# A change to a kernel

A Trainium2 kernel in raw Bass for eight cores. Each change is traced through the code before it is run; then its result is given, and at the end why.

## The inputs

From the reference program:

~~~python
D_MODEL = 2048
BATCH = 4
SEQ = 8192
DEPTH = 1
DEC_BATCH = 32
DEC_SEQ = 16
PAST_LEN = 2048
CHUNK = 64
N_LEFT_CHUNKS = 8
KV_WINDOW = N_LEFT_CHUNKS * CHUNK
BAND = KV_WINDOW + CHUNK
D_ATTN = D_MODEL // 2
N_HEADS_A = 8
HEAD_DIM = D_ATTN // N_HEADS_A
MAX_REL = 256
D_SGU = D_MODEL // 2
N_GROUPS_B = 8
GROUP_DIM_B = D_SGU // N_GROUPS_B
SGU_CHUNK = 128
D_FF = 5632
CONV_W = 3
EPS = 1e-6
SPLITS = (D_ATTN, 2 * D_ATTN, 3 * D_ATTN, 3 * D_ATTN + D_SGU, 3 * D_ATTN + 2 * D_SGU,
          3 * D_ATTN + 2 * D_SGU + D_MODEL)
D_IN = 3 * D_ATTN + 2 * D_SGU + 2 * D_MODEL
kernel_name = "hybrid_chunk_attn_sgu_convffn_step"
def setup_inputs(seed: int = 0) -> dict:
    key = jax.random.key(seed)
    ks = jax.random.split(key, 24)
    f32 = jnp.float32
    nrm = lambda k, shape, scale: jax.random.normal(k, shape, f32) * scale
    L = min(KV_WINDOW, PAST_LEN)
    return {
        "x_prompt": nrm(ks[0], (BATCH, SEQ, D_MODEL), 1.0),
        "x_sample": nrm(ks[1], (DEC_BATCH, DEC_SEQ, D_MODEL), 1.0),
        "cache_k": nrm(ks[2], (DEPTH, DEC_BATCH, L, N_HEADS_A, HEAD_DIM), 1.0),
        "cache_v": nrm(ks[3], (DEPTH, DEC_BATCH, L, N_HEADS_A, HEAD_DIM), 1.0),
        "cache_ffn_conv": nrm(ks[4], (DEPTH, DEC_BATCH, CONV_W - 1, 2 * D_FF), 1.0),
        "norm_mix_g": 1.0 + nrm(ks[5], (DEPTH, D_MODEL), 0.02),
        "w_in": nrm(ks[6], (DEPTH, D_MODEL, D_IN), D_MODEL ** -0.5),
        "rel_bias": nrm(ks[7], (DEPTH, N_HEADS_A, 2 * MAX_REL + 1), 0.5),
        "sgu_norm_g": 1.0 + nrm(ks[8], (DEPTH, D_SGU), 0.02),
        "w_s": nrm(ks[9], (DEPTH, N_GROUPS_B, SGU_CHUNK, SGU_CHUNK), SGU_CHUNK ** -0.5),
        "b_s": 1.0 + nrm(ks[10], (DEPTH, N_GROUPS_B, SGU_CHUNK), 0.1),
        "w_branch_a": nrm(ks[11], (DEPTH, D_ATTN, D_MODEL), D_ATTN ** -0.5),
        "w_branch_b": nrm(ks[12], (DEPTH, D_SGU, D_MODEL), D_SGU ** -0.5),
        "w_out": nrm(ks[13], (DEPTH, D_MODEL, D_MODEL), D_MODEL ** -0.5),
        "norm_ffn_g": 1.0 + nrm(ks[14], (DEPTH, D_MODEL), 0.02),
        "w_up": nrm(ks[15], (DEPTH, D_MODEL, 2 * D_FF), D_MODEL ** -0.5),
        "conv_w": nrm(ks[16], (DEPTH, CONV_W, 2 * D_FF), CONV_W ** -0.5),
        "conv_b": nrm(ks[17], (DEPTH, 2 * D_FF), 0.01),
        "w_down": nrm(ks[18], (DEPTH, D_FF, D_MODEL), D_FF ** -0.5),
        "norm_final_g": 1.0 + nrm(ks[19], (D_MODEL,), 0.02),
    }
~~~

## The kernel

This version passes the check below. Parts that the changes do not touch are left out, as marked.

~~~python
import numpy as np
import concourse.bass as bass
import concourse.mybir as mybir
from concourse.bass_utils import run_bass_kernel_spmd
F32 = mybir.dt.float32
BF16 = mybir.dt.bfloat16
AF = mybir.ActivationFunctionType
ALU = mybir.AluOpType
D = 2048
DIN = 9216
DFF = 5632
NH = 8
HALO = 576
NTOK = 4096
NSB = 64
NEXT = NSB + 2
WIDE = 512 + NEXT
NBLK = 144
BLOCKS = []
EPS = 1e-6
NEG = -30000.0
class _Op:
    __slots__ = ("eng", "fn", "idx", "deps", "signal", "sig_val", "dma_key", "dma_val", "waits", "gid", "total")
class Sched:
# ... lines 25 to 34 left out
        op.eng = eng
# ... lines 36 to 40 left out
        op.total = False
# ... lines 42 to 80 left out
    def op(self, eng, fn, reads=(), writes=()):
        return self._add(eng, fn, reads, writes)
    def dma(self, eng, out, in_, reads=(), writes=(), sem=None, total=False):
        self._dma_building = True
        op = self._add(eng, lambda e, out=out, in_=in_: e.dma_start(out=out, in_=in_), reads, writes)
        self._dma_building = False
        op.dma_key = sem
        op.total = total
        c = self.dma_cnt.get(sem, 0) + 1
        self.dma_cnt[sem] = c
        op.dma_val = 16 * c
        return op
    def finish(self, same_eng_dist=4):
# ... lines 94 to 114 left out
        for e in self.ENGS:
# ... lines 116 to 122 left out
            eng_sem[e] = nc.alloc_semaphore(f"s_{e}")
            print(f"[sched] {e}: {len(self.ops[e])} ops, {cnt} signals", flush=True)
        dma_sem = {k: nc.alloc_semaphore(f"d_{i}") for i, k in enumerate(self.dma_cnt)}
        print(f"[sched] {len(dma_sem)} dma sems", flush=True)
        for e in self.ENGS:
            waited = {}
            for op in self.ops[e]:
                req = {}
                for d in op.deps:
                    if d.dma_key is not None:
                        key = ("d", d.dma_key)
                        sem = dma_sem[d.dma_key]
                        val = d.dma_val
                    else:
                        key = ("e", d.eng)
                        sem = eng_sem[d.eng]
                        val = d.sig_val
                    if val > req.get(key, (None, 0))[1]:
                        req[key] = (sem, val)
                w = []
                for key, (sem, val) in req.items():
                    if val > waited.get(key, 0):
                        waited[key] = val
                        w.append((sem, val))
# ... lines 147 to 149 left out
        def run(e, eng):
            es = eng_sem[e]
            for op in self.ops[e]:
                for sem, val in op.waits:
                    eng.wait_ge(sem, val)
# ... lines 155 to 159 left out
            if e == "sp":
                for sem, val in final_waits:
                    eng.wait_ge(sem, val)
# ... lines 163 to 177 left out
    def tensor(self, name, shape, dt, off):
        return self.nc.alloc_sbuf_tensor_at(name, list(shape), dt, offset=self.base + off)
    def span(self, key, off, nb):
        assert 0 <= off and off + nb <= self.nbytes, (self.name, key, off, nb)
        self.cuts |= {off, off + nb}
        self.spans[key] = (off, off + nb)
    def keys(self, key):
        if self.marks is None:
            self.marks = sorted(self.cuts)
            self.memo = {}
        if key not in self.memo:
            a, b = self.spans[key]
            self.memo[key] = [(self.name, m) for m in self.marks if a <= m < b]
        return self.memo[key]
def build(n_main=8, do_ext=True):
    nc = bass.Bass("TRN2", target_bir_lowering=False)
    S = Sched(nc)
    BLOCKS.clear()
    def din(name, shape, dt=F32):
        return nc.dram_tensor(name, list(shape), dt, kind="ExternalInput").ap()
    def dout(name, shape):
        return nc.dram_tensor(name, list(shape), F32, kind="ExternalOutput").ap()
    def dscr(name, shape, dt=BF16):
        return nc.dram_tensor(name, list(shape), dt, kind="Internal").ap()
    xT_d = din("xT", [D, HALO + NTOK])
# ... lines 203 to 206 left out
    wblk_d = din("wblk", [NBLK, 128, 4096])
# ... lines 208 to 218 left out
    wscr = dscr("wscr", [NBLK, 128, 4096])
    tb_s = dscr("tb_s", [128, NH * 640], F32)
# ... lines 221 to 226 left out
    nvbs_d = dout("nvbs", [64, 1024])
# ... lines 228 to 230 left out
    RX = Region(nc, "RX", 32768)
# ... lines 232 to 234 left out
    xnH = RX.tensor("xnH_sb", [128, 16, HALO], BF16, 0)
# ... lines 236 to 239 left out
    VC = RX.tensor("VC_sb", [128, 4, 1024], BF16, 8192)
# ... lines 241 to 257 left out
    wbd = RX.tensor("wbd_sb", [128, NH, 64], BF16, o)
    RX.span("wbd", o, 1024)
    o += 1024
    pbN = RX.tensor("pbN_sb", [128, 512], BF16, o)
    RX.span("pbN", o, 1024)
# ... lines 263 to 268 stand in the diff
    for s_ in range(32):
        RA.span(("act", s_), ACTB * s_, ACTB)
    hst = RA.tensor("hst_sb", [128, 16, HALO], F32, 0)
    for k in range(16):
        RA.span(("hst", k), HALO * 4 * k, HALO * 4)
    OV = 24 * ACTB
    xst = RA.tensor("xst_sb", [128, 4, 512], F32, OV)
    for s_ in range(4):
# ... lines 277 to 281 left out
    for s_ in range(4):
        RA.span(("hx", s_), OV + 6912 + 288 * s_, 288)
        RA.span(("tas", s_), OV + 8064 + 256 * s_, 256)
    RT = Region(nc, "RT", 20608)
    TB = RT.tensor("TB_sb", [128, NH, 640], F32, 0)
# ... lines 287 to 298 left out
    tmpf = sb("tmpf_sb", [128, NTMP, 514], F32)
    NPB = 3
    pbf = sb("pbf_sb", [128, NPB, 512], BF16)
    NWB = 5
    wbuf = sb("wbuf_sb", [128, NWB, 4096], BF16)
# ... lines 304 to 308 left out
    onesb = sb("onesb_sb", [128, 128], BF16)
    honesb = sb("honesb_sb", [128, 128], BF16)
    onesD = sb("onesD_sb", [128, 128], BF16)
    hist = sb("hist_sb", [128, 88, 2], F32)
    cols = sb("cols_sb", [128, 64], F32)
    print("[build] sbuf bytes remaining", nc.sbuf_bytes_remaining, flush=True)
    ps = [nc.alloc_psum_tensor(f"ps{i}", [128, 512], F32) for i in range(8)]
    st = {"mm": 0, "tmp": 0, "pb": 0, "wb": 0, "ev": 0, "hx": 0, "col": 0, "su": 0}
    resv = set()
    def next_mm():
        while True:
            i = st["mm"] % 8
            st["mm"] += 1
            if i not in resv:
                return i
# ... lines 324 to 327 left out
    def next_pb():
        i = st["pb"] % NPB
        st["pb"] += 1
        return i
# ... lines 332 to 338 left out
    def A(s):
        return RA.keys(("act", s))
    def pk(b):
        return [("ps", b)]
    TBK = [RT.keys(("TB", h)) for h in range(NH)]
    TBALL = sum(TBK, [])
    def mm(b, out, lhsT, rhs, start, stop, reads, skip=False):
        S.op("pe", lambda e: e.matmul(out, lhsT, rhs, start=start, stop=stop, skip_group_check=skip),
# ... lines 347 to 367 stand in the diff
            scr_idx[rk] = len(scr_idx)
            assert scr_idx[rk] < NBLK
# ... lines 370 to 383 stand in the diff
        S.dma("sp", dst, src, reads=(), writes=keys, sem=("setup", st["su"]))
    for k in range(16):
        S.dma("sp", xT[:, k, :], xT_d[k * 128:(k + 1) * 128, HALO:HALO + 512], reads=(), writes=X(k), sem=("x", k))
    S.dma("sp", xTe[:], xe_d, reads=(), writes=sum([XE(k) for k in range(16)], []), sem="xe")
    setup_load(gcols[:], gcols_d, ["gcols"])
    for k in range(16):
        S.dma("sp", hst[:, k, :], xT_d[k * 128:(k + 1) * 128, 0:HALO], reads=(), writes=RA.keys(("hst", k)), sem=("hst", k))
# ... lines 391 to 396 left out
    def rkeys(c0, n):
        return [("rinv", v) for v in (False, True) if (c0 + n > 512 if v else c0 < 512)]
    class Stats:
        def __init__(self, sets, lag=2):
# ... lines 401 to 409 left out
        def chunk(self, si, src, keys, eng):
            c0, n = self.sets[si]
            p = next_pb()
            if eng == "act":
                S.op("act", lambda e: e.activation(pbf[:, p, 0:n], src, AF.Square), reads=keys, writes=[("pb", p)])
            else:
                S.op("dve", lambda e: e.tensor_tensor(pbf[:, p, 0:n], src, src, ALU.mult), reads=keys, writes=[("pb", p)])
            self.pend.append((si, p, n))
            while len(self.pend) > self.lag:
                self._mm()
# ... lines 420 to 467 left out
    S.dma("sp", tb_s, TB[:].rearrange("p h m -> p (h m)"), reads=TBALL, writes=["tb_s"], sem="tbst")
# ... lines 469 to 471 left out
    for g in range(NH):
        t = 4 + (g % 2)
        S.dma("sp", tmpf[:, t, 0:128], wsT_d[g], reads=(), writes=[("tmpf", t)], sem=("tmpf", t))
# ... lines 475 to 480 left out
    for s_ in range(4):
        S.dma("sp", wbd[16 * s_:16 * s_ + 16, :, 16 * s_:16 * s_ + 16], wsT[0:16, :, 0:16], reads=["wsT"] + KWBD,
              writes=[("wbdl", s_)], sem="wbdl", total=True)
# ... lines 484 to 497 left out
    def fm_group(nk, lhs_of, wkeys, rhs_of, rhs_keys, sets):
        banks = [next_mm() for _ in sets]
# ... lines 500 to 503 left out
    def xn_rhs(k, c0, n):
        return xn[:, k, c0:c0 + n]
    def xn_keys(k):
        return [("xn", k)]
    def act_rhs(slot_of):
# ... lines 509 to 515 stand in the diff
        for hf in range(2):
            b = next_mm()
            for k in range(16):
                wv, wk = wl[2 * hf + k // 8]
                mm(b, ps[b][0:nt, 0:512], lhs_of(k), wv[:, k % 8, :], k == 0, k == 15, wk + lhs_keys(k))
            t = next_tmp()
            ts.append(t)
            S.op("act", lambda e, b=b, t=t: e.activation(tmpf[0:nt, t, 0:512], ps[b][0:nt, 0:512], AF.Gelu),
                 reads=pk(b), writes=[("tmpf", t)])
            p = next_pb()
            S.op("dve", lambda e, t=t, p=p, hf=hf: e.scalar_tensor_tensor(
                pbf[0:nt, p, 0:512], tmpf[0:nt, t, 0:512], 1.0, tmpf[0:nt, t, 0:512], ALU.mult, ALU.mult,
                accum_out=cols[0:nt, c + hf:c + hf + 1]),
# ... lines 529 to 538 stand in the diff
                 reads=[("tmpf", t), ("cols", c + 3)], writes=dkeys(hf))
        if out_dram is not None:
            for hf in range(2):
                t = ts[hf]
                tg = next_tmp()
                S.dma("sp", tmpf[0:64, tg, 0:512], gsgu_d[hf * 512:hf * 512 + 512].partition_broadcast(64), reads=(),
                      writes=[("tmpf", tg)], sem=("tmpf", tg))
                S.op("dve", lambda e, t=t, tg=tg: e.scalar_tensor_tensor(tmpf[0:64, t, 0:512], tmpf[0:64, t, 0:512],
                                                                        cols[0:64, c + 3:c + 4], tmpf[0:64, tg, 0:512],
                                                                        ALU.mult, ALU.mult),
                     reads=[("tmpf", t), ("tmpf", tg), ("cols", c + 3)], writes=[("tmpf", t)])
                S.dma("act", out_dram[:, hf * 512:hf * 512 + 512], tmpf[0:64, t, 0:512], reads=[("tmpf", t)], writes=(),
                      sem=("tmpf", t))
# ... lines 552 to 563 stand in the diff
            for cc in range(2):
                c = c2 + cc
                banks = fm_group(16, lambda k: wv[:, k, cc * 128:(cc + 1) * 128], wk, xn_rhs, xn_keys, sets)
                for b, (c0, n) in zip(banks, sets):
                    S.op("act", lambda e, b=b, c0=c0, n=n, c=c: e.activation(act[:, 8 + c, c0:c0 + n], ps[b][:, 0:n], AF.Gelu),
                         reads=pk(b), writes=A(8 + c))
    def sgu_stage(first):
        for g in range(NH):
            b = next_mm()
            for j in range(4):
                mm(b, ps[b][:, j * 128:(j + 1) * 128], act[:, 16 + 2 * j + g // 4, (g % 4) * 128:(g % 4 + 1) * 128],
                   wsT[:, g, :], True, True, A(16 + 2 * j + g // 4) + ["wsT"])
            t = next_tmp()
            S.op("dve", lambda e, g=g, b=b, t=t: e.scalar_tensor_tensor(
                tmpf[:, t, 0:512].rearrange("p (j i) -> p j i", i=128), ps[b][:, 0:512].rearrange("p (j i) -> p j i", i=128),
                gcols[:, 48 + g:49 + g], BS[:, g, :].unsqueeze(1).to_broadcast([128, 4, 128]), ALU.mult, ALU.add),
                reads=pk(b) + ["BS", "gcols"], writes=[("tmpf", t)])
            S.op("dve", lambda e, g=g, t=t: e.tensor_tensor(act[:, 8 + g, 0:512], tmpf[:, t, 0:512], act[:, 8 + g, 0:512], ALU.mult),
                 reads=[("tmpf", t)] + A(8 + g), writes=A(8 + g))
            if first:
                b = next_mm()
                sl = slice((g % 4) * 128, (g % 4 + 1) * 128)
                mm(b, ps[b][:, 0:64], act[0:64, 24 + g // 4, sl], wbd[0:64, g, :], True, True,
                   A(24 + g // 4) + KWBD + [("wbdl", q) for q in range(4)])
                mm(b, ps[b][:, 64:66], act[:, 26 + g // 4, sl], wsT[:, g, 126:128], True, True, A(26 + g // 4) + ["wsT"])
                t = next_tmp()
                S.op("dve", lambda e, g=g, b=b, t=t: e.scalar_tensor_tensor(
                    tmpf[:, t, 0:64].rearrange("p (s i) -> p s i", i=16), ps[b][:, 0:64].rearrange("p (s i) -> p s i", i=16),
                    gcols[:, 48 + g:49 + g], BS[:, g, 0:16].unsqueeze(1).to_broadcast([128, 4, 16]), ALU.mult, ALU.add),
                    reads=pk(b) + ["BS", "gcols"], writes=[("tmpf", t)])
                S.op("dve", lambda e, g=g, b=b, t=t: e.scalar_tensor_tensor(
                    tmpf[:, t, 64:66], ps[b][:, 64:66], gcols[:, 48 + g:49 + g], BS[:, g, 126:128], ALU.mult, ALU.add),
                    reads=pk(b) + ["BS", "gcols"], writes=[("tmpf", t)])
                S.op("dve", lambda e, g=g, t=t: e.tensor_tensor(act[:, 8 + g, 512:WIDE], tmpf[:, t, 0:NEXT], act[:, 8 + g, 512:WIDE],
                                                                ALU.mult),
                     reads=[("tmpf", t)] + A(8 + g), writes=A(8 + g))
# ... lines 600 to 609 left out
    def evac_k(c, b, c0, n, slot0, out_kv):
        for kind, a, m, off in pieces(c0, n):
            if kind == "m":
                pos = slot0 * 128 + a
                copy_op(ev_eng(), KT[:, c, pos:pos + m], ps[b][:, off:off + m], pk(b), kt_keys(c, pos, m))
                if out_kv:
                    t = next_tmp()
                    copy_op("act", tmpf[:, t, 0:m], ps[b][:, off:off + m], pk(b), [("tmpf", t)])
                    S.dma("act", nk_d[c * 128:(c + 1) * 128, a:a + m], tmpf[:, t, 0:m], reads=[("tmpf", t)], writes=(),
                          sem=("tmpf", t))
            else:
# ... lines 621 to 623 left out
                S.dma("act", nks_d[c * 128:(c + 1) * 128, :], tmpf[:, t, 0:64], reads=[("tmpf", t)], writes=(), sem=("tmpf", t))
    def evac_kh(c, banks):
        copy_op("act", kx[:, c, :], ps[banks[0]][:, 0:64], pk(banks[0]), RX.keys("kx"))
        copy_op("dve", KT[:, c, 512:736], ps[banks[0]][:, 64:288], pk(banks[0]), kt_keys(c, 512, 224))
        copy_op("act", KT[:, c, 736:1024], ps[banks[1]][:, 0:288], pk(banks[1]), kt_keys(c, 736, 288))
    def v_block(wl, lhs_of, lhs_keys, nt, hf, dst, dkeys, out=None, eng=None, step=None):
        b = next_mm()
        for k in range(16):
            wv, wk = wl[k // 8]
# ... lines 633 to 637 left out
        if out is not None:
            t = next_tmp()
            copy_op("act", tmpf[0:n2, t, 0:512], ps[b][0:n2, 0:512], pk(b), [("tmpf", t)])
            S.dma("act", out, tmpf[0:n2, t, 0:512], reads=[("tmpf", t)], writes=(), sem=("tmpf", t))
# ... lines 642 to 645 left out
    def v_half(hf, slot0, first, out_kv):
        wl = v_loads(hf)
        cs = slice(hf * 512, hf * 512 + 512)
        for j in range(4):
            yield from v_block(wl, lambda k, j=j: xn[:, k, j * 128:(j + 1) * 128], xn_keys, 128, hf,
                               VR[:, slot0 + j, cs], [("VR", slot0 + j, hf)],
                               out=nv_d[j * 128:(j + 1) * 128, cs] if out_kv else None, step=True)
        if first:
            yield from v_block(wl, lambda k: xn[:, k, 512:WIDE], xn_keys, NEXT, hf, VS[0:64, cs], RX.keys("VS"),
                               out=nvs_d[:, cs], step=True)
            for j in range(4):
                yield from v_block(wl, lambda k, j=j: xnH[:, k, 64 + 128 * j:192 + 128 * j], lambda k: RX.keys(("xnH", k)), 128, hf,
                                   VR[:, 4 + j, cs], [("VR", 4 + j, hf)], step=True)
            yield from v_block(wl, lambda k: xnH[:, k, 0:64], lambda k: RX.keys(("xnH", k)), 64, hf, vx[0:64, cs],
                               RX.keys("vx"), step=True)
    def fm_steps(lhs_of, wk, sets, banks, rhs=xn_rhs, rkeys=xn_keys):
        for k in range(16):
            for b, (c0, n) in zip(banks, sets):
# ... lines 664 to 685 stand in the diff
    def gate_load(f2, which):
        c0 = (5120 if which == 0 else 7168) + f2 * 128
        return wload("w_in", 0, 16, c0, c0 + 256)
    def run_all(gen):
        for _ in gen:
            pass
    held = {}
    def gate_fill(fs, sets, wg):
        for f in fs:
            for which in range(2):
                wv, wk = wg[which]
                banks = [next_mm() for _ in sets]
                for b in banks:
                    resv.add(b)
                yield from fm_steps(lambda k: wv[:, k, (f % 2) * 128:(f % 2 + 1) * 128], wk, sets, banks)
                held[(f, which)] = banks
                yield
# ... lines 703 to 720 stand in the diff
            c0 = max(2 * kb, 2 * b0)
# ... lines 722 to 728 stand in the diff
        sbk = AT_S[n % 2]
        mm(sbk, ps[sbk][:, 0:nq], KT[:, h, sl * 128:(sl + 1) * 128], act[:, h, q0:q0 + nq], True, True, [("KT", h, sl)] + A(h))
        t = next_tmp()
        S.op("dve", lambda e: e.scalar_tensor_tensor(tmpf[:, t, 0:nq], ps[sbk][:, 0:nq], 60.0, TB[:, h, m0:m0 + nq],
                                                     ALU.min, ALU.add), reads=pk(sbk) + TBK[h], writes=[("tmpf", t)])
        p = next_pb()
        S.op("act", lambda e: e.activation(pbf[:, p, 0:nq], tmpf[:, t, 0:nq], AF.Exp), reads=[("tmpf", t)], writes=[("pb", p)])
        it["p"] = p
    def attn_back(it):
        h, sl, q0, nq, p = it["h"], it["sl"], it["q0"], it["nq"], it["p"]
        mm(AT_O, ps[AT_O][:, q0:q0 + nq], VR[:, sl, h * 128:(h + 1) * 128], pbf[:, p, 0:nq], it["first"], False,
# ... lines 740 to 791 stand in the diff
                cnt["end"] = True
            cnt["pulled"] += 1
        def after_item():
            cnt["items"] += 1
            want = total * cnt["items"] / 64
            while cnt["pulled"] < want and not cnt["end"]:
                pull()
# ... lines 799 to 805 stand in the diff
        for n in range(len(items) + LA):
            if n >= LA:
                attn_back(items[n - LA])
            if n < len(items):
                ready(items[n]["h"])
                attn_front(n, items[n])
            if n >= LA:
# ... lines 813 to 828 stand in the diff
                if r < 4:
                    mm(sb_, ps[sb_][:, cb:cb + 2], KT[:, h, (7 - r) * 128:(8 - r) * 128], act[:, h, 576:578], True, True,
                       [("KT", h, 7 - r)] + AQ[h])
                else:
                    mm(sb_, ps[sb_][0:64, cb:cb + 2], kx[:, h, :], act[:, h, 576:578], True, True, RX.keys("kx") + AQ[h])
        t = next_tmp()
        for r in range(5):
            np_ = 128 if r < 4 else 64
            m0 = 126 + 128 * r if r < 4 else 574
            S.op("dve", lambda e, r=r, np_=np_, m0=m0, t=t: e.scalar_tensor_tensor(
# ... lines 839 to 856 stand in the diff
                cb = r * 16 + h * 2
                if r < 4:
# ... lines 859 to 915 stand in the diff
            wa = wload("w_a", 0, 8, f2 * 128, (f2 + 2) * 128)
            wb = wload("w_b", 0, 8, f2 * 128, (f2 + 2) * 128)
            for cc in range(2):
                f = f2 + cc
                cs = slice(cc * 128, (cc + 1) * 128)
                tt = []
                for which, (wg, wbr, base) in enumerate(((wga, wa, 24), (wgb, wb, 8))):
                    wv, wk = wg
                    if (f, which) in held:
                        banks = held.pop((f, which))
                        for b in banks:
                            resv.discard(b)
                    else:
                        banks = fm_group(16, lambda k: wv[:, k, cs], wk, xn_rhs, xn_keys, sets)
# ... lines 930 to 934 left out
                    banks = fm_group(8, lambda k: vv[:, k, cs], vk, act_rhs(lambda k: base + k), lambda k: A(base + k), sets)
# ... lines 936 to 945 left out
    def out_proj(sets, first):
        stt = Stats([(0, 512), (512, NEXT)] if first else [(0, 512)])
        for c2 in range(0, 16, 2):
            wv, wk = wload("w_out", 0, 16, c2 * 128, (c2 + 2) * 128)
            for cc in range(2):
                c = c2 + cc
                banks = fm_group(16, lambda k: wv[:, k, cc * 128:(cc + 1) * 128], wk, act_rhs(mslot), lambda k: A(mslot(k)), sets)
# ... lines 953 to 990 left out
        kh, kt = RA.keys(("hx", i)), RA.keys(("tas", i))
# ... lines 992 to 1024 left out
    def ffn(sets, first, side):
# ... lines 1026 to 1030 left out
        for (ga0, ga1) in ((0, 6), (6, 11)):
# ... lines 1032 to 1068 left out
            for f2 in range(0, 16, 2):
                banks = [[next_mm() for _ in dsets] for _ in range(2)]
                for s0, s1 in halves:
                    wv, wk = wload("w_down", kc0 + s0, kc0 + s1, f2 * 128, (f2 + 2) * 128)
# ... lines 1073 to 1093 left out
    def final_out(i, first):
        for k in range(16):
# ... lines 1096 to 1098 left out
            S.dma("sp", y_d[k * 128:(k + 1) * 128, i * 512:(i + 1) * 512], xT[:, k, :], reads=X(k), writes=(), sem=("x", k))
        if first:
            for k in range(16):
                S.op("dve", lambda e, k=k: e.scalar_tensor_tensor(xTe[:, k, 0:NSB], xTe[:, k, 0:NSB], gcols[:, 32 + k:33 + k],
                                                                  rinv[:, 512:576], ALU.mult, ALU.mult),
                     reads=XE(k) + ["gcols", RI[1]], writes=XE(k))
            S.dma("sp", ys_d, xTe[:, :, 0:NSB], reads=sum([XE(k) for k in range(16)], []), writes=(), sem="ys")
            S.dma("sp", ncs_d, hsh[:].rearrange("p c s t -> p (c s t)"), reads=RA.keys("hsh"), writes=(), sem="ncs")
    def x_resid(i):
# ... lines 1108 to 1121 stand in the diff
            for k in range(16):
                s_ = load(k)
                stt.chunk(0, xst[:, s_, :], RA.keys(("xst", s_)), "act")
                if k % 2 == 1:
                    yield "up"
            yield "up"
            while True:
                r = yield "wait"
# ... lines 1130 to 1132 left out
        gen = up()
        next_k = {"k": 0}
        state = {"done": False}
        def side(what):
            if what == "up":
                if not state["done"] and next(gen) == "wait":
                    state["done"] = True
            elif what == "mid":
                while not state["done"]:
                    if next(gen) == "wait":
# ... lines 1143 to 1147 left out
            else:
                for _ in range(3):
# ... lines 1150 to 1153 left out
                    s_ = load(k)
                    S.op("dve", lambda e, k=k, s_=s_: e.scalar_tensor_tensor(
                        xn[:, k, 0:512], xst[:, s_, :], gcols[:, k:k + 1], rinv[:, 0:512], ALU.mult, ALU.mult),
                        reads=RA.keys(("xst", s_)) + ["gcols", RI[0]], writes=[("xn", k)])
        return side
    wl = None
# ... lines 1160 to 1182 stand in the diff
        final_out(i, first)
        if i + 1 < n_main:
            x_resid(i + 1)
    S.dma("sp", ncp_d, hist[:].rearrange("p c t -> p (c t)"), reads=[("hist", c) for c in range(88)], writes=(), sem="ncp")
    S.finish()
    return nc
# ... lines 1189 to 1206 left out
def make_in_maps(inp, n_cores=8):
# ... lines 1208 to 1223 left out
    for i, (n, k0, k1, c0, c1) in enumerate(BLOCKS):
        nk, ncol = k1 - k0, c1 - c0
# ... lines 1226 to 1251 left out
        cc = cconv[4 * c:4 * c + 4].transpose(2, 0, 1).reshape(88, 128, 8)
# ... lines 1253 to 1285 left out
~~~

## The check

Each version is built for the chip and then run in the instruction-level simulator with its race detector on. The run must end, and the outputs must be finite and agree with the reference within bounds. A version can fail by a data race, a semaphore race, a deadlock, NaN or inf, wrong values, a read of memory that it has not written, or a refusal by the build. The simulator fills memory that was never written with NaN and refuses most reads of bytes that still belong to an earlier tile.

## Change 1, to the kernel above

~~~diff
--- before.py
+++ after.py
@@ -263,6 +263,9 @@
     o += 1024
     pbH = RX.tensor("pbH_sb", [128, 80], BF16, o)
     RX.span("pbH", o, 160)
+    o += 160
+    pbE = RX.tensor("pbE_sb", [128, 512], BF16, o)
+    RX.span("pbE", o, 1024)
     ACTB = WIDE * 2
     RA = Region(nc, "RA", 32 * ACTB)
     act = RA.tensor("act_sb", [128, 32, WIDE], BF16, 0)
@@ -347,21 +350,33 @@
              reads=reads, writes=pk(b))
     scr_idx = {}
     scr_state = {}
-    wring = {"slots": [(wbuf[:, i, :], [("wb", i)], i) for i in range(NWB)]}
+    wring = {"slots": [(wbuf[:, i, :], [("wb", i)], i) for i in range(NWB)], "n": 0}
     def extra_slots(on):
+        flush_stores(0)
         base = [(wbuf[:, i, :], [("wb", i)], i) for i in range(NWB)]
         if on:
             base += [(wx[i][:, :], RT.keys(("wx", i)), NWB + i) for i in range(2)]
         wring["slots"] = base
         st["wb"] = 0
     pend_store = []
+    def flush_stores(age):
+        while pend_store and wring["n"] - pend_store[0][0] >= age:
+            _, bi, flat, wkeys, sid, rk, n = pend_store.pop(0)
+            S.dma("sp", wscr[bi, :, 0:n], flat, reads=wkeys, writes=[("scr",) + rk], sem=("wbst", sid))
+    def keeps(rk, bi, uses):
+        if uses == 0:
+            return (rk[0] == "w_in" and rk[3] < 5120) or bi % 4 == 0
+        if uses == 1:
+            return bi % 4 == 1 or bi % 8 == 3
+        return True
     def wload(tag, k0, k1, c0, c1):
         ap, wkeys, sid = wring["slots"][st["wb"] % len(wring["slots"])]
         st["wb"] += 1
         nk = k1 - k0
         ncol = c1 - c0
         assert nk * ncol <= 4096
-        flat = ap[:, 0:nk * ncol]
+        n = nk * ncol
+        flat = ap[:, 0:n]
         view = flat.rearrange("p (k c) -> p k c", c=ncol)
         rk = (tag, k0, k1, c0, c1)
         if rk not in scr_idx:
@@ -370,14 +385,17 @@
             BLOCKS.append(rk)
         bi = scr_idx[rk]
         uses = scr_state.get(rk, 0)
-        keep = uses == 1 or (uses == 0 and bi % 5 in (0, 2, 4))
-        if uses == 2:
-            S.dma("sp", flat, wscr[bi, :, 0:nk * ncol], reads=[("scr",) + rk], writes=wkeys, sem=("wb", sid))
+        wring["n"] += 1
+        flush_stores(2)
+        if uses == "kept":
+            S.dma("sp", flat, wscr[bi, :, 0:n], reads=[("scr",) + rk], writes=wkeys, sem=("wb", sid))
         else:
-            S.dma("pool", flat, wblk_d[bi, :, 0:nk * ncol], reads=(), writes=wkeys, sem=("wbc", sid))
-            if keep:
-                S.dma("sp", wscr[bi, :, 0:nk * ncol], flat, reads=wkeys, writes=[("scr",) + rk], sem=("wbst", sid))
-            scr_state[rk] = 2 if keep else 1
+            S.dma("pool", flat, wblk_d[bi, :, 0:n], reads=(), writes=wkeys, sem=("wbc", sid))
+            if keeps(rk, bi, uses):
+                pend_store.append((wring["n"], bi, flat, wkeys, sid, rk, n))
+                scr_state[rk] = "kept"
+            else:
+                scr_state[rk] = uses + 1
         return view, wkeys
     def setup_load(dst, src, keys):
         st["su"] += 1
@@ -509,7 +527,7 @@
         return lambda k, c0, n: act[:, slot_of(k), c0:c0 + n]
     def vb_loads():
         return [wload("w_in", 8 * q, 8 * q + 8, 4096 + 512 * hf, 4096 + 512 * hf + 512) for hf in range(2) for q in range(2)]
-    def vb_block(wl, lhs_of, lhs_keys, nt, dst, dkeys, out_dram=None):
+    def vb_block(wl, lhs_of, lhs_keys, nt, dst, dkeys, out_dram=None, by_act=False):
         c = 2 + 4 * (st["col"] % 12)
         st["col"] += 1
         ts = []
@@ -529,10 +547,16 @@
                 reads=[("tmpf", t)], writes=[("pb", p), ("cols", c + hf)])
         S.op("dve", lambda e: e.tensor_tensor(cols[0:nt, c + 2:c + 3], cols[0:nt, c:c + 1], cols[0:nt, c + 1:c + 2], ALU.add),
              reads=[("cols", c), ("cols", c + 1)], writes=[("cols", c + 2)])
-        S.op("dve", lambda e: e.tensor_scalar(cols[0:nt, c + 2:c + 3], cols[0:nt, c + 2:c + 3], 1.0 / 1024, EPS, ALU.mult, ALU.add),
-             reads=[("cols", c + 2)], writes=[("cols", c + 2)])
-        S.op("pool", lambda e: e.tensor_tensor(cols[0:nt, c + 3:c + 4], cols[0:nt, c + 2:c + 3], cols[0:nt, 1:2], ALU.pow),
-             reads=[("cols", c + 2), "cols"], writes=[("cols", c + 3)])
+        if by_act:
+            S.op("act", lambda e: e.activation(cols[0:nt, c + 3:c + 4], cols[0:nt, c + 2:c + 3], AF.Ln, bias=cols[0:nt, 0:1],
+                                               scale=1.0 / 1024), reads=[("cols", c + 2), "cols"], writes=[("cols", c + 3)])
+            S.op("act", lambda e: e.activation(cols[0:nt, c + 3:c + 4], cols[0:nt, c + 3:c + 4], AF.Exp, scale=-0.5),
+                 reads=[("cols", c + 3)], writes=[("cols", c + 3)])
+        else:
+            S.op("dve", lambda e: e.tensor_scalar(cols[0:nt, c + 2:c + 3], cols[0:nt, c + 2:c + 3], 1.0 / 1024, EPS, ALU.mult, ALU.add),
+                 reads=[("cols", c + 2)], writes=[("cols", c + 2)])
+            S.op("pool", lambda e: e.tensor_tensor(cols[0:nt, c + 3:c + 4], cols[0:nt, c + 2:c + 3], cols[0:nt, 1:2], ALU.pow),
+                 reads=[("cols", c + 2), "cols"], writes=[("cols", c + 3)])
         for hf in range(2):
             t = ts[hf]
             S.op("dve", lambda e, t=t, hf=hf: e.tensor_scalar(dst(hf), tmpf[0:nt, t, 0:512], cols[0:nt, c + 3:c + 4], None, ALU.mult),
@@ -552,12 +576,12 @@
     def vb_stage(first, wl):
         for j in range(4):
             vb_block(wl, lambda k, j=j: xn[:, k, j * 128:(j + 1) * 128], xn_keys, 128,
-                     lambda hf, j=j: act[:, 16 + 2 * j + hf, 0:512], lambda hf, j=j: A(16 + 2 * j + hf))
+                     lambda hf, j=j: act[:, 16 + 2 * j + hf, 0:512], lambda hf, j=j: A(16 + 2 * j + hf), by_act=first)
         if first:
             vb_block(wl, lambda k: xnH[:, k, 448:576], lambda k: RX.keys(("xnH", k)), 128,
-                     lambda hf: act[:, 26 + hf, 0:512], lambda hf: A(26 + hf))
+                     lambda hf: act[:, 26 + hf, 0:512], lambda hf: A(26 + hf), by_act=True)
             vb_block(wl, lambda k: xn[:, k, 512:WIDE], xn_keys, NEXT,
-                     lambda hf: act[0:NEXT, 24 + hf, 0:512], lambda hf: A(24 + hf), out_dram=nvbs_d)
+                     lambda hf: act[0:NEXT, 24 + hf, 0:512], lambda hf: A(24 + hf), out_dram=nvbs_d, by_act=True)
     def u_stage(sets):
         for c2 in range(0, 8, 2):
             wv, wk = wload("w_in", 0, 16, 3072 + c2 * 128, 3072 + (c2 + 2) * 128)
@@ -664,22 +688,15 @@
                 mm(b, ps[b][:, 0:n], lhs_of(k), rhs(k, c0, n), k == 0, k == 15, wk + rkeys(k))
             if k % 4 == 3 and k != 15:
                 yield
-    def qk_chunk(wv, wk, cc, c, kind, sets, slot0, out_kv, first):
-        lhs = lambda k: wv[:, k, cc * 128:(cc + 1) * 128]
+    def qk_chunk(wv, wk, cc, c, kind, sets, slot0, out_kv):
         banks = [next_mm() for _ in sets]
-        yield from fm_steps(lhs, wk, sets, banks)
+        yield from fm_steps(lambda k: wv[:, k, cc * 128:(cc + 1) * 128], wk, sets, banks)
         for b, (c0, n) in zip(banks, sets):
             if kind == "q":
                 evac_q(c, b, c0, n)
             else:
                 evac_k(c, b, c0, n, slot0, out_kv)
         yield
-        if kind == "k" and first:
-            hb = [next_mm(), next_mm()]
-            yield from fm_steps(lhs, wk, [(0, 288), (288, 288)], hb, rhs=lambda k, c0, n: xnH[:, k, c0:c0 + n],
-                                rkeys=lambda k: RX.keys(("xnH", k)))
-            evac_kh(c, hb)
-            yield
     def qk_load(kind, pr):
         c0 = (0 if kind == "q" else 1024) + pr * 256
         return wload("w_in", 0, 16, c0, c0 + 256)
@@ -703,18 +720,18 @@
     AT_S, AT_O, AT_D = (4, 5), 6, 7
     def ring_slot(b):
         return b % 8
-    def finish_head(T, o_ap, d_ap, dst, dkeys, view=None):
+    def finish_head(T, ob, db, dst, dkeys, view=None, eng="pool"):
         t = next_tmp()
         t2 = next_tmp()
         n = T
-        S.op("act", lambda e: e.activation(tmpf[:, t, 0:n], d_ap, AF.Ln), reads=pk(AT_D), writes=[("tmpf", t)])
-        S.op("act", lambda e: e.copy(tmpf[:, t2, 0:n], o_ap), reads=pk(AT_O), writes=[("tmpf", t2)])
+        S.op("act", lambda e: e.activation(tmpf[:, t, 0:n], ps[db][:, 0:n], AF.Ln), reads=pk(db), writes=[("tmpf", t)])
+        S.op("act", lambda e: e.copy(tmpf[:, t2, 0:n], ps[ob][:, 0:n]), reads=pk(ob), writes=[("tmpf", t2)])
         S.op("act", lambda e: e.activation(tmpf[:, t, 0:n], tmpf[:, t, 0:n], AF.Exp, scale=-1.0),
              reads=[("tmpf", t)], writes=[("tmpf", t)])
         a0, a1 = tmpf[:, t2, 0:n], tmpf[:, t, 0:n]
         if view is not None:
             a0, a1 = view(a0), view(a1)
-        S.op("pool", lambda e: e.tensor_tensor(dst, a0, a1, ALU.mult), reads=[("tmpf", t2), ("tmpf", t)], writes=dkeys)
+        S.op(eng, lambda e: e.tensor_tensor(dst, a0, a1, ALU.mult), reads=[("tmpf", t2), ("tmpf", t)], writes=dkeys)
     def attention_items(h, b0, masked_halo):
         items = []
         for kb in range(b0 - 4, b0 + 4):
@@ -722,7 +739,7 @@
             c1 = min(2 * kb + 9, 2 * (b0 + 4) - 1)
             items.append(dict(h=h, kb=kb, q0=64 * (c0 - 2 * b0), nq=64 * (c1 - c0 + 1), m0=64 * c0 - 128 * kb, sl=ring_slot(kb),
                               first=kb == b0 - 4, last=kb == b0 + 3, ones=honesb if masked_halo and kb < 0 else onesb,
-                              okey="honesb" if masked_halo and kb < 0 else "onesb"))
+                              okey="honesb" if masked_halo and kb < 0 else "onesb", eng="dve" if masked_halo else "pool"))
         return items
     def attn_front(n, it):
         h, sl, q0, nq, m0 = it["h"], it["sl"], it["q0"], it["nq"], it["m0"]
@@ -740,52 +757,8 @@
            [("VR", sl, h // 4), ("pb", p)], skip=True)
         mm(AT_D, ps[AT_D][:, q0:q0 + nq], it["ones"][:], pbf[:, p, 0:nq], it["first"], False, [it["okey"], ("pb", p)], skip=True)
         if it["last"]:
-            finish_head(512, ps[AT_O][:, 0:512], ps[AT_D][:, 0:512], act[:, 24 + h, 0:512], A(24 + h))
-    def attention_tile(b0, first, sets, out_kv):
-        resv.update([4, 5, 6, 7])
-        slot0 = ring_slot(b0)
-        run_all(v_half(0, slot0, first, out_kv))
-        wq = {}
-        state = {"have": set(), "v1": False}
-        def need(kind, pr):
-            if (kind, pr) not in wq:
-                wq[(kind, pr)] = qk_load(kind, pr)
-            return wq[(kind, pr)]
-        def chunk(kind, c):
-            wv, wk = need(kind, c // 2)
-            yield from qk_chunk(wv, wk, c % 2, c, kind, sets, slot0, out_kv, first)
-            state["have"].add((kind, c))
-        if first:
-            run_all(v_half(1, slot0, first, out_kv))
-            state["v1"] = True
-            for c in range(8):
-                run_all(chunk("k", c))
-            run_all(chunk("q", 0))
-        else:
-            run_all(chunk("q", 0))
-            run_all(chunk("k", 0))
-        nf = 1 if first else 2
-        def fillers():
-            order = [("k", c) for c in range(1, 8)] + [("q", c) for c in range(1, 8)]
-            for c in range(1, 4):
-                if not first:
-                    need("q", c // 2)
-                    yield from chunk("q", c)
-                    yield from chunk("k", c)
-                else:
-                    yield from chunk("q", c)
-            if not first:
-                yield from v_half(1, slot0, first, out_kv)
-                state["v1"] = True
-            for c in range(4, 8):
-                yield from chunk("q", c)
-                if not first:
-                    yield from chunk("k", c)
-            wg = [gate_load(0, 0), gate_load(0, 1)]
-            held["w"] = wg
-            yield from gate_fill(range(nf), sets, wg)
-        gen = fillers()
-        total = 7 * 4 + 2 * nf * 4 + (0 if first else 7 * 4 + 16)
+            finish_head(512, AT_O, AT_D, act[:, 24 + h, 0:512], A(24 + h), eng=it["eng"])
+    def attention_run(b0, first, gen, total, state, v1_late):
         cnt = {"pulled": 0, "items": 0, "end": False}
         def pull():
             if next(gen, "end") == "end":
@@ -799,7 +772,7 @@
         def ready(h):
             while not (("q", h) in state["have"] and ("k", h) in state["have"]):
                 pull()
-            while h >= 4 and not state["v1"]:
+            while h >= 4 and v1_late and not state["v1"]:
                 pull()
         items = sum([attention_items(h, b0, first) for h in range(NH)], [])
         LA = 2
@@ -813,16 +786,76 @@
                 after_item()
         while not cnt["end"]:
             pull()
-        if first:
-            ext_attention()
+    def qk_maker(sets, slot0, out_kv, state):
+        wq = {}
+        def chunk(kind, c):
+            if (kind, c // 2) not in wq:
+                wq[(kind, c // 2)] = qk_load(kind, c // 2)
+            wv, wk = wq[(kind, c // 2)]
+            yield from qk_chunk(wv, wk, c % 2, c, kind, sets, slot0, out_kv)
+            state["have"].add((kind, c))
+        return chunk, wq
+    def attention_tile(b0, sets, out_kv):
+        resv.update([4, 5, 6, 7])
+        slot0 = ring_slot(b0)
+        state = {"have": set(), "v1": False}
+        chunk, wq = qk_maker(sets, slot0, out_kv, state)
+        run_all(v_half(0, slot0, False, out_kv))
+        run_all(chunk("q", 0))
+        run_all(chunk("k", 0))
+        def fillers():
+            for c in range(1, 4):
+                yield from chunk("q", c)
+                yield from chunk("k", c)
+            yield from v_half(1, slot0, False, out_kv)
+            state["v1"] = True
+            for c in range(4, 8):
+                yield from chunk("q", c)
+                yield from chunk("k", c)
+            wg = [gate_load(0, 0), gate_load(0, 1)]
+            held["w"] = wg
+            yield from gate_fill(range(2), sets, wg)
+        attention_run(b0, False, fillers(), 7 * 8 + 16 + 16, state, True)
         resv.difference_update([4, 5, 6, 7])
-    def cache_load(s):
+    def kv_first(sets, state, chunk, wq):
+        for c0 in (0, 2):
+            for c in (c0, c0 + 1):
+                run_all(chunk("k", c))
+            if c0 == 2:
+                for c in range(4):
+                    run_all(k_halo(wq[("k", c // 2)], c))
+        for c in range(4, 8):
+            run_all(chunk("k", c))
+            run_all(k_halo(wq[("k", c // 2)], c))
+        for hf in range(2):
+            run_all(v_half(hf, 0, True, False))
+    def k_halo(w, c):
+        wv, wk = w
+        hb = [next_mm(), next_mm()]
+        yield from fm_steps(lambda k: wv[:, k, (c % 2) * 128:(c % 2 + 1) * 128], wk, [(0, 288), (288, 288)], hb,
+                            rhs=lambda k, c0, n: xnH[:, k, c0:c0 + n], rkeys=lambda k: RX.keys(("xnH", k)))
+        evac_kh(c, hb)
+        yield
+    def attention_first(sets, state, chunk):
+        resv.update([4, 5, 6, 7])
+        run_all(chunk("q", 0))
+        def fillers():
+            for c in range(1, 8):
+                yield from chunk("q", c)
+            yield from ext_steps()
+        attention_run(0, True, fillers(), 7 * 4 + 10, state, False)
+        resv.difference_update([4, 5, 6, 7])
+    def k_cache_load(s):
         S.dma("pool", KC[:], ckT_d[s].rearrange("h d k -> d h k"), reads=(), writes=RX.keys("KC"), sem="KC")
+    def v_cache_load(s):
         S.dma("pool", VC[:], cv_d[s].rearrange("(b p) f -> p b f", p=128), reads=(), writes=RX.keys("VC"), sem="VC")
-    def ext_attention():
+    def ext_steps():
         AQ = [A(h) for h in range(NH)]
-        cache_load(0)
-        sb_ = AT_S[0]
+        AO = sum([A(24 + h) for h in range(NH)], [])
+        KH, KN = RX.keys("pbH"), RX.keys("pbN")
+        k_cache_load(0)
+        v_cache_load(0)
+        sb_ = next_mm()
         for r in range(5):
             for h in range(NH):
                 cb = r * 16 + h * 2
@@ -839,18 +872,18 @@
                 tmpf[0:np_, t, r * 16:r * 16 + 16].rearrange("p (h i) -> p h i", i=2),
                 ps[sb_][0:np_, r * 16:r * 16 + 16].rearrange("p (h i) -> p h i", i=2), 60.0, TB[0:np_, :, m0:m0 + 2],
                 ALU.min, ALU.add), reads=pk(sb_) + TBALL, writes=[("tmpf", t)])
-        KH = RX.keys("pbH")
         S.op("act", lambda e, t=t: e.activation(pbH[:, 0:64], tmpf[:, t, 0:64], AF.Exp), reads=[("tmpf", t)], writes=KH)
         S.op("act", lambda e, t=t: e.activation(pbH[0:64, 64:80], tmpf[0:64, t, 64:80], AF.Exp), reads=[("tmpf", t)], writes=KH)
-        sn = AT_S[1]
+        sn = next_mm()
         for h in range(NH):
             mm(sn, ps[sn][0:64, 0:512].rearrange("p (s h i) -> p h s i", h=NH, i=16)[:, h], kTs[:, h, :],
                act[:, h, 512:576].rearrange("p (s i) -> p s i", i=16), True, True, RX.keys("kTs") + AQ[h])
         t = next_tmp()
         S.op("dve", lambda e, t=t: e.scalar_tensor_tensor(tmpf[0:64, t, 0:512], ps[sn][0:64, 0:512], 60.0, TBn[0:64, :], ALU.min, ALU.add),
              reads=pk(sn) + KTBN, writes=[("tmpf", t)])
-        KN = RX.keys("pbN")
         S.op("act", lambda e, t=t: e.activation(pbN[0:64, :], tmpf[0:64, t, 0:512], AF.Exp), reads=[("tmpf", t)], writes=KN)
+        yield
+        ob, db = next_mm(), next_mm()
         first = True
         for r in range(5):
             for h in range(NH):
@@ -859,57 +892,58 @@
                     lv, pv, kv = VR[:, 7 - r, h * 128:(h + 1) * 128], pbH[:, cb:cb + 2], [("VR", 7 - r, h // 4)]
                 else:
                     lv, pv, kv = vx[0:64, h * 128:(h + 1) * 128], pbH[0:64, cb:cb + 2], RX.keys("vx")
-                mm(AT_O, ps[AT_O][:, h * 2:h * 2 + 2], lv, pv, first, False, kv + KH, skip=True)
+                mm(ob, ps[ob][:, h * 2:h * 2 + 2], lv, pv, first, False, kv + KH, skip=True)
                 first = False
         for r in range(5):
             np_ = 128 if r < 4 else 64
-            mm(AT_D, ps[AT_D][:, 0:16], onesb[0:np_, :], pbH[0:np_, r * 16:r * 16 + 16], r == 0, False, ["onesb"] + KH, skip=True)
-        AO = sum([A(24 + h) for h in range(NH)], [])
-        finish_head(16, ps[AT_O][:, 0:16], ps[AT_D][:, 0:16], act[:, 24:32, 576:578], AO,
-                    view=lambda a: a.rearrange("p (h i) -> p h i", i=2))
+            mm(db, ps[db][:, 0:16], onesb[0:np_, :], pbH[0:np_, r * 16:r * 16 + 16], r == 0, False, ["onesb"] + KH, skip=True)
+        finish_head(16, ob, db, act[:, 24:32, 576:578], AO, view=lambda a: a.rearrange("p (h i) -> p h i", i=2), eng="dve")
+        yield
         for s in range(4):
-            if s > 0:
-                cache_load(s)
-            sk = AT_S[s % 2]
+            sk = next_mm()
             for kt in range(4):
                 for h in range(NH):
                     cb = kt * 128 + h * 16
                     mm(sk, ps[sk][:, cb:cb + 16], KC[:, h, kt * 128:(kt + 1) * 128], act[:, h, 512 + 16 * s:528 + 16 * s], True, True,
                        RX.keys("KC") + AQ[h])
+            if s < 3:
+                k_cache_load(s + 1)
             t = next_tmp()
             for kt in range(4):
                 S.op("dve", lambda e, kt=kt, t=t, sk=sk: e.scalar_tensor_tensor(
                     tmpf[:, t, kt * 128:kt * 128 + 128].rearrange("p (h i) -> p h i", i=16),
                     ps[sk][:, kt * 128:kt * 128 + 128].rearrange("p (h i) -> p h i", i=16), 60.0,
                     TB[:, :, 512 - 128 * kt:528 - 128 * kt], ALU.min, ALU.add), reads=pk(sk) + TBALL, writes=[("tmpf", t)])
-            p = next_pb()
-            S.op("act", lambda e, p=p, t=t: e.activation(pbf[:, p, 0:512], tmpf[:, t, 0:512], AF.Exp), reads=[("tmpf", t)],
-                 writes=[("pb", p)])
+            KE = RX.keys("pbE")
+            S.op("act", lambda e, t=t: e.activation(pbE[:, 0:512], tmpf[:, t, 0:512], AF.Exp), reads=[("tmpf", t)], writes=KE)
+            yield
+            ob, db = next_mm(), next_mm()
             first = True
             for kt in range(5):
                 for h in range(NH):
                     if kt < 4:
-                        lv, pv = VC[:, kt, h * 128:(h + 1) * 128], pbf[:, p, kt * 128 + h * 16:kt * 128 + h * 16 + 16]
-                        rk = RX.keys("VC") + [("pb", p)]
+                        lv, pv = VC[:, kt, h * 128:(h + 1) * 128], pbE[:, kt * 128 + h * 16:kt * 128 + h * 16 + 16]
+                        rk = RX.keys("VC") + KE
                     else:
                         lv, pv = VS[0:64, h * 128:(h + 1) * 128], pbN[0:64, s * 128 + h * 16:s * 128 + h * 16 + 16]
                         rk = RX.keys("VS") + KN
-                    mm(AT_O, ps[AT_O][:, h * 16:h * 16 + 16], lv, pv, first, False, rk, skip=True)
+                    mm(ob, ps[ob][:, h * 16:h * 16 + 16], lv, pv, first, False, rk, skip=True)
                     first = False
             for kt in range(5):
                 if kt < 4:
-                    mm(AT_D, ps[AT_D][:, 0:128], onesb[:], pbf[:, p, kt * 128:kt * 128 + 128], kt == 0, False,
-                       ["onesb", ("pb", p)], skip=True)
+                    mm(db, ps[db][:, 0:128], onesb[:], pbE[:, kt * 128:kt * 128 + 128], kt == 0, False, ["onesb"] + KE, skip=True)
                 else:
-                    mm(AT_D, ps[AT_D][:, 0:128], onesb[0:64, :], pbN[0:64, s * 128:s * 128 + 128], False, False, ["onesb"] + KN,
-                       skip=True)
-            finish_head(128, ps[AT_O][:, 0:128], ps[AT_D][:, 0:128], act[:, 24:32, 512 + 16 * s:528 + 16 * s], AO,
-                        view=lambda a: a.rearrange("p (h i) -> p h i", i=16))
+                    mm(db, ps[db][:, 0:128], onesb[0:64, :], pbN[0:64, s * 128:s * 128 + 128], False, False, ["onesb"] + KN, skip=True)
+            if s < 3:
+                v_cache_load(s + 1)
+            finish_head(128, ob, db, act[:, 24:32, 512 + 16 * s:528 + 16 * s], AO,
+                        view=lambda a: a.rearrange("p (h i) -> p h i", i=16), eng="dve")
+            yield
     def mslot(f):
         return f if f < 8 else 8 + f
     def merge(sets):
         for f2 in range(0, 16, 2):
-            if f2 == 0:
+            if "w" in held:
                 wga, wgb = held.pop("w")
             else:
                 wga, wgb = gate_load(f2, 0), gate_load(f2, 1)
@@ -1108,14 +1142,14 @@
         for k in range(16):
             S.dma("sp", xT[:, k, :], xT_d[k * 128:(k + 1) * 128, HALO + 512 * i:HALO + 512 * (i + 1)], reads=(), writes=X(k),
                   sem=("x", k))
-    def next_norm(i, nst):
+    def next_norm(i, nst, queue):
         col = HALO + 512 * i
         cnt = {"n": 0}
         def load(k):
             s_ = cnt["n"] % nst
             cnt["n"] += 1
-            S.dma("pool", xst[:, s_, :], xT_d[k * 128:(k + 1) * 128, col:col + 512], reads=(), writes=RA.keys(("xst", s_)),
-                  sem=("xst", s_))
+            S.dma(queue, xst[:, s_, :], xT_d[k * 128:(k + 1) * 128, col:col + 512], reads=(), writes=RA.keys(("xst", s_)),
+                  sem=("xst", queue, s_))
             return s_
         def up():
             stt = Stats([(0, 512)])
@@ -1160,23 +1194,30 @@
     for i in range(n_main):
         first = i == 0
         sets = XS0 if first else XS
-        if wl is None:
-            wl = vb_loads()
-        if i == 1:
-            S.dma("sp", TB[:].rearrange("p h m -> p (h m)"), tb_s, reads=["tb_s"], writes=TBALL, sem="tbst")
-        vb_stage(first, wl)
-        u_stage(sets)
-        sgu_stage(first)
-        attention_tile(4 * i, first, sets, i == n_main - 1)
         if first:
+            state = {"have": set(), "v1": True}
+            chunk, wq = qk_maker(sets, 0, False, state)
+            kv_first(sets, state, chunk, wq)
+            vb_stage(first, vb_loads())
+            u_stage(sets)
+            sgu_stage(first)
+            attention_first(sets, state, chunk)
             for k in range(16):
                 S.dma("sp", xT[:, k, :], xT_d[k * 128:(k + 1) * 128, HALO:HALO + 512], reads=(), writes=X(k), sem=("x", k))
             S.dma("sp", xTe[:], xe_d, reads=(), writes=sum([XE(k) for k in range(16)], []), sem="xe")
+        else:
+            vb_stage(first, wl)
+            if i == 1:
+                for h in range(NH):
+                    S.dma("act", TB[:, h, :], tb_s[:, h * 640:(h + 1) * 640], reads=["tb_s"], writes=TBK[h], sem=("tbl", h))
+            u_stage(sets)
+            sgu_stage(first)
+            attention_tile(4 * i, sets, i == n_main - 1)
         merge(sets)
         if first:
             S.dma("sp", hsh[:], cconv_d.rearrange("p (c s t) -> p c s t", s=4, t=2), reads=(), writes=RA.keys("hsh"), sem="hsh")
         out_proj(sets, first)
-        side = next_norm(i + 1, 2 if first else 4) if i + 1 < n_main else (lambda what: None)
+        side = next_norm(i + 1, 2 if first else 4, "act" if i < 3 else "pool") if i + 1 < n_main else (lambda what: None)
         stt = ffn(sets, first, side)
         wl = vb_loads() if i + 1 < n_main else None
         stt.end()
~~~

### Trace

1. The hunks in order.
   - `pbE` in RX after `pbH`, 1024 bytes.
   - Delayed scratch stores: `pend_store`, `flush_stores`, `keeps`, sems `("wbst", sid)`.
   - `vb_block`: `by_act` path, Ln then Exp on `cols`.
   - `vb_stage` passes `by_act`.
   - `qk_chunk` loses the halo part.
   - `finish_head` takes banks and an engine.
   - Attention items carry `eng`.
   - `attention_tile` splits into `attention_run`, `qk_maker`, `kv_first`, `k_halo` and `attention_first`.
   - KC and VC loads split; `ext_steps` is a generator on banks from `next_mm`.
   - `merge` tests `"w" in held`.
   - `next_norm` takes a queue, sem `("xst", queue, s_)`.
   - Main loop: first tile reordered, TB reload moved to eight DMAs on act.

2. `pbE` space. `o` moves past `pbH` by 160, so the spans do not meet. The span is added before any shown `RX.keys` call, and the assert checks it against 32768. Visible parts: `xnH` 18432, `wbd` 1024, `pbN` 1024, `pbH` 160, `pbE` 1024, plus `kx`, `vx`, `VS`, `kTs` of about 6144 by their shapes if they lie in this run. That gives 27808. The left-out lines may add more; the total cannot be formed exactly. No printed overflow.

3. Can a delayed store read a reused slot? Load n=1 takes slot 0 and is queued as entry 1. At load 3, `3 - 1 >= 2` issues `S.dma("sp", wscr..., flat, reads=wkeys, ...)`. Slot 0 is next written by load 6, recorded after the store, so the write-after-read dependency on `("wb", 0)` holds. With seven slots the gap is wider. `extra_slots` resets `st["wb"] = 0` but first calls `flush_stores(0)`, so a pending store from a `wx` slot is recorded before TB can be rewritten. Closed.

4. Can a "kept" load precede its store? `scr_state[rk] = "kept"` is set at once, while the store comes up to two loads later. A fault needs the same `rk` again at the next load. Within a tile, printed calls use distinct tuples; `vb_loads` gives four and repeats only a tile later. `keeps` sees integers 0, 1, 2 since `uses == "kept"` is tested first. The scratch key then orders read after store. Stores left at the end have no reader.

5. Store semaphores: consecutive stores of slot sid share `("wbst", sid)`. The load between them waits for the first store, and the second store waits for that load, so they are never both in flight.

6. `by_act`: Ln of `cols[c+2]/1024 + cols[0]`, then Exp with scale -0.5, gives the inverse root if column 0 holds EPS. The write of column 0 is in left-out lines; the key `"cols"` is read, and column 1 holds the old pow exponent under the same key. `c` starts at 2, so no block writes columns 0 or 1. Ln to Exp is a same-engine read after write, recorded on `("cols", c+3)` for `finish`. Operands are SBUF fp32, legal on ScalarE. The DVE read of `c + 3` depends on the last act writer.

7. Weight lifetime in `kv_first`. Chunks k0, k1 load pair 0 into slot 0; k2, k3 load pair 1 into slot 1. Then `k_halo(wq[...], c)` for c=0..3 reads slots 0 and 1, one load later at most. Chunks 4, 5 use pair 2 and 6, 7 pair 3, each followed directly by its halo. `v_half` adds two loads per half. `vb_loads` takes four fresh slots of five, and `vb_stage` adds none. Closed.

8. Does the early K/V work overwrite anything? `evac_kh` writes `kx` and KT 512..1023; main K goes to KT 0..511; V goes to slots 0..3 and 4..7. These match `ring_slot`, -4..-1 mapping to 4..7. `vb_stage` still reads `xnH` 448:576 afterwards. VC at 8192 overlaps `xnH`, but `v_cache_load(0)` is recorded after all `xnH` readers, under region cuts. All that `attention_first` reads is written: `("k", c)` is in `have`, both V halves are done.

9. Banks in `ext_steps`. `resv` holds 4..7, so `next_mm` returns 0..3. Is a bank live across a `yield`? `sb_` and `sn` are read before the first yield; `ob, db` are taken after it and read by `finish_head` before the next; `sk` likewise. Lambdas capture `sb_` late, but it is assigned once; `sk` is a default argument. Only this generator draws from 0..3 meanwhile, since attention uses 4..7. In `ob` one start at (r=0, h=0) clears the bank's bits, and the disjoint columns then overwrite before accumulating, as the Trainium skill's PSUM page describes.

10. Data across yields. `pbE` is private and fully written: four blocks of 128 columns, then Exp over 512. Using `pbf` with `NPB = 3` would have rested on the pacing across the `yield`. Its readers finish before the next Exp by `KE`. The KC reload is recorded after the KC matmuls and the VC reload after the VC matmuls, s=0..2; each sem has one load in flight. `pbN` and `pbH` are written in the first segment.

11. Ext needs all q: `fillers` runs chunks q1..q7 before it, q0 earlier. Outputs go to `act[:, 24:32, 512:578]` under `A(24+h)`, ordered with the main heads' writes. `sgu_stage` reads of slots 24..27 precede. DVE multiplies two SBUF tensors, both starting at partition 0: legal.

12. `merge`: the first tile finds no `"w"` and loads; later tiles pop once at f2=0. `gate_fill` with two f and two gates reserves four banks, 0..3, after its last other use, and 4..7 are released before `merge`.

13. TB reload: tile 1's `vb_stage` and `u_stage` do not read TB. Eight act DMAs write `TBK[h]` with `reads=["tb_s"]`; RT keys order them after readers of `wx`. Slices are 640 wide on both sides, each with its own sem.

14. `xst` queue change: the sem name includes the queue, so act and pool increments stay apart; a slot's next load follows its reader. fp32 to fp32 needs no cast, so act may issue it, per the DMA page. The slot spans are unchanged.

15. Deadlock: every dependency points backward in recorded order and each engine runs in that order; the deferred stores keep this. Distinct blocks are the same tuples, so `NBLK` holds. Added semaphores are about a dozen.

16. No fault was met. The riskiest new access is the delayed store reading a ring slot, closed by `flush_stores(2)` ahead of a reuse five loads later and `flush_stores(0)` in `extra_slots`. Remaining doubt lies in column 0 of `cols` and RX room. A pass is forecast.

Verdict before the run: it passes the check (chance of passing: 85 in 100).

### Result

The version passed the check. It also gave the right result on a Trainium2 chip.

## Why change 1 passed

A near version produced NaN or inf:

~~~text
NonfiniteError: wscr has 327680 nan elements, 100%
~~~

From that version to this one:

~~~diff
--- before.py
+++ after.py
@@ -351,5 +351,5 @@
     scr_idx = {}
     scr_state = {}
-    wring = {"slots": [(wbuf[:, i, :], [("wb", i)], i) for i in range(NWB)]}
+    wring = {"slots": [(wbuf[:, i, :], [("wb", i)], i) for i in range(NWB)], "n": 0}
     def extra_slots(on):
         flush_stores(0)
@@ -360,7 +360,7 @@
         st["wb"] = 0
     pend_store = []
-    def flush_stores(left):
-        while len(pend_store) > left:
-            bi, flat, wkeys, sid, rk, n = pend_store.pop(0)
+    def flush_stores(age):
+        while pend_store and wring["n"] - pend_store[0][0] >= age:
+            _, bi, flat, wkeys, sid, rk, n = pend_store.pop(0)
             S.dma("sp", wscr[bi, :, 0:n], flat, reads=wkeys, writes=[("scr",) + rk], sem=("wbst", sid))
     def keeps(rk, bi, uses):
@@ -386,5 +386,6 @@
         bi = scr_idx[rk]
         uses = scr_state.get(rk, 0)
-        flush_stores(1)
+        wring["n"] += 1
+        flush_stores(2)
         if uses == "kept":
             S.dma("sp", flat, wscr[bi, :, 0:n], reads=[("scr",) + rk], writes=wkeys, sem=("wb", sid))
@@ -392,5 +393,5 @@
             S.dma("pool", flat, wblk_d[bi, :, 0:n], reads=(), writes=wkeys, sem=("wbc", sid))
             if keeps(rk, bi, uses):
-                pend_store.append((bi, flat, wkeys, sid, rk, n))
+                pend_store.append((wring["n"], bi, flat, wkeys, sid, rk, n))
                 scr_state[rk] = "kept"
             else:
~~~

The weak point is the delayed store. A block counts as kept at once (`scr_state[rk] = "kept"`), but its write to `wscr` is recorded later. It must come before the slot's reuse and before any load of that block from `wscr`. Here `wring["n"] += 1` and `flush_stores(2)` run on every `wload`, so an entry leaves by the second load after its own, while the slot returns only after five.

The near version's `flush_stores(1)` counts entries, so the last one leaves only when another block is kept or `extra_slots` flushes. By `keeps`, every block is kept by its third use. After that nothing is appended, the last entry stays, and the next load of that block finds no earlier store to depend on. It reads `wscr` bytes never written, which the simulator holds as NaN: "100%" fits that, where a stale slot would have given finite wrong values. The 327680 elements are 128 partitions of 2560, which fits ten chunks of 256 columns, so likely a `w_down` block of the second group, `(6, 11)`. That the block is this one, and that no left-out `extra_slots` call flushes first, is likely rather than shown.

The deciding rule is that `Sched` orders a read only behind writes already recorded. The lines of `_add` that collect `deps` are left out, so this is inferred from the one-pass recording and fits the near version's failure.

The trace in hindsight. The forecast was right. Steps 3 and 4 decided it: the store is issued at load 3, slot 0 returns at load 6, and the block would have to be loaded again at the very next load to be read too early. The recounts hold: 27808 bytes in step 2, and exactly 12 added semaphores for "about a dozen" in step 15 (eight `tbl`, four more `xst`). Step 2 rested on left-out spans and step 6 on the left-out write of `cols` column 0; the pass settles both. Step 4 also leaned on "printed calls use distinct tuples", while the `w_down` bounds are left out; the pass settles that too.

To carry over. When a store is deferred but its block is marked available at once, check that the flush depends on something that still advances after the last block is queued, and that it comes before both the slot's reuse and the first read back.
